# A change to a kernel

A Trainium2 kernel in raw Bass. Each change is traced through the code before it is run; then its result is given, and at the end why.

## The inputs

From the reference program:

~~~python
D_MODEL = 1024
BATCH = 1
SEQ = 1024
DEPTH = 2
CHUNK = 64
Q_BLOCK = 128
CONV_K = 4
EPS = 1e-6
GLA_HEADS = 4
GLA_DK = 64
GLA_DV = 128
GLA_QK = GLA_HEADS * GLA_DK
GLA_WIDTH = GLA_HEADS * GLA_DV
GLA_GATE_RANK = 16
GLA_GATE_TEMP = 16.0
DIFF_HEADS = 4
DIFF_DH = 64
DIFF_DV = 2 * DIFF_DH
DIFF_QK = DIFF_HEADS * 2 * DIFF_DH
DIFF_WIDTH = DIFF_HEADS * DIFF_DV
MIX_WIDTH = GLA_WIDTH + DIFF_WIDTH
GLA_CONV_WIDTH = 2 * GLA_QK + GLA_WIDTH
SPLIT_SIZES = (GLA_QK, GLA_QK, GLA_WIDTH, GLA_GATE_RANK, GLA_WIDTH,
               DIFF_QK, DIFF_QK, DIFF_WIDTH, DIFF_WIDTH)
IN_WIDTH = 2 * GLA_QK + 2 * GLA_WIDTH + GLA_GATE_RANK + 2 * DIFF_QK + 2 * DIFF_WIDTH
DEPTH_2 = 1
MLA_HEADS = 8
MLA_Q_LORA = 256
MLA_KV_LORA = 128
MLA_NOPE_DIM = 64
MLA_ROPE_DIM = 32
MLA_V_DIM = 64
ROPE_THETA = 10000.0
SC_DIM = 256
SC_WIDTH = 3
SSD_HEADS = 4
SSD_HEAD_DIM = 64
SSD_GROUPS = 2
SSD_STATE = 128
SSD_CONV_WIDTH = 4
SSD_CHUNK = 128
FFN_DIM = 2816
FFN_CONV_WIDTH = 3
NORM_EPS = 1e-6
def setup_inputs(seed=0):
    out = dict(first_inputs(seed))
    for name, value in second_inputs(seed + 1).items():
        if name != "x":
            out[name + "_2"] = value
    return out
def setup_inputs(seed=0):
    import zlib
    import numpy as np
    out = dict(_drawn_inputs(seed))
    spreads = {}
    factors = {'norm_g': 5.982,
     'b_gk': 8.0,
     'gla_norm_g': 8.0,
     'qn_g': 8.0,
     'kn_g': 8.0,
     'lam_q1': 5.635,
     'lam_k1': 4.347,
     'lam_q2': 4.485,
     'lam_k2': 5.793,
     'diff_norm_g': 8.0,
     'norm_mix_post_2': 28.408,
     'norm_ffn_pre_2': 20.184,
     'norm_ffn_post_2': 40.248,
     'mla_q_norm_2': 8.0,
     'mla_kv_norm_2': 8.0,
     'ssd_conv_b_2': 25.193,
     'ssd_d_2': 62.608,
     'ssd_norm_2': 37.64,
     'ffn_conv_b_2': 19.897,
     'ssd_dt_bias_2': 8.0,
     'ssd_a_log_2': 5.022}
    for name, (base, spread) in spreads.items():
        noise = np.random.default_rng([zlib.crc32(name.encode()), seed]).standard_normal(out[name].shape)
        drawn = base * np.exp(spread * noise) if base else spread * noise
        out[name] = __import__('jax').numpy.asarray(drawn.astype(out[name].dtype))
    for name, factor in factors.items():
        out[name] = (out[name] * factor).astype(out[name].dtype)
    return out
~~~

## The kernel

This version passes the check below. Parts that the changes do not touch are left out, as marked.

~~~python
import math
from contextlib import ExitStack
import concourse.bass as bass
from concourse import mybir
F32 = mybir.dt.float32
F32R = mybir.dt.float32r
BF16 = mybir.dt.bfloat16
I32 = mybir.dt.int32
ACT = mybir.ActivationFunctionType
ALU = mybir.AluOpType
AX_X = mybir.AxisListType.X
P = 128
S = 1024
D = 1024
NT = S // P
# ... lines 16 to 24 left out
GLA_H, GLA_DK, GLA_DV, RANK = 4, 64, 128, 16
GLA_QK, GLA_W = GLA_H * GLA_DK, GLA_H * GLA_DV
# ... lines 27 to 51 left out
    def mark(self, ins):
        ins.then_inc(self.sem, 1)
        self.n += 1
        return self.n
    def settle(self):
        self.eng.wait_ge(self.sem, self.n)
# ... lines 58 to 66 left out
        block = ctx.enter_context(nc.Block())
# ... lines 68 to 88 left out
        block = ctx.enter_context(nc.Block())
# ... lines 90 to 103 left out
def load_columns(nc, m, stage, rows, cols, extra_dma=(), after=None):
    n = max(r + c for r, c, _, _, _ in rows)
    with ExitStack() as ctx:
# ... lines 107 to 109 left out
        block = ctx.enter_context(nc.Block())
        @block.gpsimd
        def _(pool):
            pool.memset(buf[:, :], 0.0).then_inc(s_zero, 1)
        @block.sync
        def _(sp):
            sp.wait_ge(s_zero, 1)
            for r, c, w, o, src in rows:
                sp.dma_start(buf[r:r + c, o:o + w], src).then_inc(s_rows, 16)
            for dst, src in extra_dma:
                sp.dma_start(dst, src, allow_slow_non_contiguous=True).then_inc(s_extra, 16)
            if extra_dma:
                sp.wait_ge(s_extra, 16 * len(extra_dma))
        @block.tensor
        def _(pe):
            pe.wait_ge(s_rows, 16 * len(rows))
            nc.tensor.transpose(m.ps[:, 0, 0:P], buf[:, :], m.ident[:, :]).then_inc(s_turned, 1)
        @block.vector
        def _(dve):
            dve.wait_ge(s_turned, 1)
            nc.vector.tensor_copy(cols, m.ps[:, 0, 0:n]).then_inc(s_cols, 1)
def stage_norm(nc, m, stage, x, gain, shift):
    with ExitStack() as ctx:
        s_act, s_r, s_xn, s_turned, s_f, s_hi, s_lo, s_dve = semaphores(
            nc, ctx, m, stage, "act r xn turned f hi lo dve")
        junk = ctx.enter_context(nc.sbuf_tensor(f"{stage}_junk", [P, D], F32))
        xn = ctx.enter_context(nc.sbuf_tensor(f"{stage}_xn", [P, NT, D], F32))
        f = ctx.enter_context(nc.sbuf_tensor(f"{stage}_f", [P, 2, 512], F32))
        ssq = ctx.enter_context(nc.sbuf_tensor(f"{stage}_ssq", [P, NT], F32))
        r = ctx.enter_context(nc.sbuf_tensor(f"{stage}_r", [P, NT], F32))
        block = ctx.enter_context(nc.Block())
# ... lines 141 to 146 left out
        def _(act):
# ... lines 148 to 159 left out
            for u in range(units):
# ... lines 161 to 163 left out
                if shift:
                    ins = nc.scalar.activation(f[:, u % 2, :], m.ps[:, u % NBANK, :], ACT.Identity,
                                               bias=shift(u % KC), scale=gain(u % KC))
# ... lines 167 to 170 left out
        def _(dve):
            for i in range(NT):
                dve.wait_ge(s_r, i // 4 + 1)
                nc.vector.tensor_scalar(xn[:, i, :], x[:, i, :], r[:, i:i + 1], None, ALU.mult).then_inc(s_xn, 1)
            for u in range(units):
                dve.wait_ge(s_f, u + 1)
                nc.vector.tensor_copy(hi_of(u), f[:, u % 2, :]).then_inc(s_hi, 1)
                dve.wait_ge(s_hi, u + 1)
                nc.vector.tensor_tensor(lo_of(u), f[:, u % 2, :], hi_of(u).bitcast(F32),
                                        ALU.subtract).then_inc(s_lo, 1)
# ... lines 181 to 198 left out
def stage_project(nc, m, stage, jobs, lhs_hi, lhs_lo, act_unit, dve_unit, evac_by, extra="", setup=None,
                  raws=1, pe_before=None, pe_job=None, pool_job=None, sp_before=None, act_before=None, dve_before=None, pool_before=None,
                  act_after=None, dve_after=None, sp_after=None):
    with ExitStack() as ctx:
# ... lines 203 to 206 left out
        q.free, q.mm = s_free, s_mm
# ... lines 208 to 211 left out
        block = ctx.enter_context(nc.Block())
# ... lines 213 to 225 left out
        def hi(act, t):
# ... lines 227 to 230 left out
            nc.scalar.activation(m.w_hi[:, t % 2, 0:w], raw[:, t % raws, 0:w], ACT.Copy).then_inc(s_hi, 1)
# ... lines 232 to 271 left out
        def _(dve):
            if dve_before:
                dve_before(dve, q)
            for t, job in enumerate(jobs):
                for g, u in enumerate(job.units, first[t]):
                    if "V" in evac_by(job):
                        dve_unit(dve, q, g, job, u, psum(g, job))
            if dve_after:
                dve_after(dve, q)
        @block.tensor
        def _(pe):
            if pe_before:
                pe_before(pe, q)
            for t, job in enumerate(jobs):
# ... lines 286 to 290 left out
                for g, (a, b) in enumerate(job.units, first[t]):
# ... lines 292 to 294 left out
                    for c in range(job.chunks):
                        a_hi, a_lo = job.lhs(c) if job.lhs else (lhs_hi[:, c, :], lhs_lo[:, c, :])
                        if job.kind == "F":
                            toks = slice(512 * b, 512 * b + 512)
# ... lines 299 to 301 left out
                        else:
                            toks = slice(P * a, P * a + P)
# ... lines 304 to 311 left out
class ConvTiles:
# ... lines 313 to 321 left out
    def act(self, act, q, g, n, half, psum):
# ... lines 323 to 326 left out
        nc.scalar.activation(q.u[:, n % 2, pad + 512 * half:pad + 512 * half + 512], psum,
                             ACT.Copy).then_inc(q.free[g % NBANK], 1)
    def silu(self, act, q, n):
        act.wait_ge(q.extra["conv"], n + 1)
        bias = self.bias_col(n) if self.bias_col else 0.0
        self.nc.scalar.activation(self.out(n), q.cv[:, n % 2, :], ACT.Silu, bias=bias).then_inc(q.extra["silu"], 1)
# ... lines 333 to 355 left out
        block = ctx.enter_context(nc.Block())
        n = 2 * D // WCOLS
        @block.sync
        def _(sp):
            for t in range(n):
                if t >= nbuf:
                    sp.wait_ge(s_mm, t - nbuf + 1)
                sp.dma_start(raw[:, t % nbuf], wtile(w_ada, WCOLS * t, WCOLS)).then_inc(s_raw[t % nbuf], 16)
        @block.tensor
        def _(pe):
            for t in range(n):
                pe.wait_ge(s_raw[t % nbuf], 16 * (t // nbuf + 1))
                for sub in range(2):
                    col = 2 * t + sub
                    for c in range(KC):
                        mm = nc.tensor.matmul(m.ps[:, 0, col:col + 1], raw[:, t % nbuf, c, P * sub:P * sub + P],
                                              m.cact[:, c:c + 1], start=(c == 0), stop=(c == KC - 1))
                mm.then_inc(s_mm, 1)
# ... lines 374 to 385 left out
def stage_gla_project(nc, m, w_in, feat, glr, z):
    jobs = [Job("conv", wtile(w_in, WCOLS * j, WCOLS), KC, WCOLS, "F") for j in range(4)]
    jobs += [Job("z", wtile(w_in, C_GLR + ZCOLS * j, ZCOLS), KC, ZCOLS, "T") for j in range(3)]
    conv = ConvTiles(nc, CONV_K, lambda n, j: m.cols[:, m.C_CONV + 8 * j + n:m.C_CONV + 8 * j + n + 1], None,
                     lambda n: feat[:, n, :])
    nconv = 8
    def act_unit(act, q, g, job, u, psum):
# ... lines 393 to 402 left out
        lo = ZCOLS * j - RANK
        if j == 0:
            nc.scalar.activation(glr[:, i, :], psum[:, 0:RANK], ACT.Copy)
        a = RANK if j == 0 else 0
# ... lines 407 to 412 left out
                  setup=lambda ctx, q: conv.setup(ctx, q, "glap"), dve_before=conv.pads)
def stage_gla(nc, m, feat, glr, z, mix, w_gk, b_gk):
    pairs = GLA_H // 2
    with ExitStack() as ctx:
        (s_w, s_turn, s_kv, s_glr, s_gate, s_abs, s_act, s_la, s_suf, s_dec, s_kd, s_u, s_st, s_o, s_sq, s_r,
         s_y, s_yt, s_mix, s_dve, s_init) = semaphores(
            nc, ctx, m, "gla", "w turn kv glr gate abs act la suf dec kd u st o sq r y yt mix dve init")
        def sb(name, shape):
# ... lines 421 to 437 stand in the diff
            sp.dma_start(bgk[:, :], b_gk).then_inc(s_w, 16)
        @block.tensor
        def _(pe):
            def turn(i):
                toks = slice(P * i, P * i + P)
# ... lines 443 to 453 stand in the diff
                    pe.wait_ge(s_w, 32)
                if i >= 1:
                    pe.wait_ge(s_la, i)
                nc.tensor.matmul(ps[:, 2, 0:GLA_QK], glrT[:, i % 2, :], wgk[:, :], start=True, stop=False)
                nc.tensor.matmul(ps[:, 2, 0:GLA_QK], m.ones[0:1, :], bgk[:, :], start=False,
                                 stop=True).then_inc(s_gate, 1)
            def decays(i):
                pe.wait_ge(s_la, i + 1)
                if i >= 1:
                    pe.wait_ge(s_dec, 2 * i)
                nc.tensor.matmul(ps[:, 3, 0:GLA_QK], m.suffix16[:, :], la[:, i % 2, :], start=True, stop=True)
                for p in range(pairs):
                    mm = nc.tensor.matmul(ps[:, 3, 256 + 2 * p:258 + 2 * p], la[:, i % 2, P * p:P * p + P],
                                          m.chunk16[:, :], start=True, stop=True)
                mm.then_inc(s_suf, 1)
            def states(i):
                pe.wait_ge(s_kd, i + 1)
                pe.wait_ge(s_kv, 2 * i + 2)
                if i >= 1:
                    pe.wait_ge(s_st, 4 * i)
                for c in range(2):
# ... lines 475 to 481 stand in the diff
            def outputs(i):
                pe.wait_ge(s_st, 4 * (i + 1))
                if i >= 1:
                    pe.wait_ge(s_y, i)
                for c in range(2):
                    toks = slice(P * i + 64 * c, P * i + 64 * c + 64)
                    for h in range(GLA_H):
                        rows = slice(64 * (h % 2), 64 * (h % 2) + 64)
                        mm = nc.tensor.matmul(ps[64 * c:64 * c + 64, 6 + h % 2, P * (h // 2):P * (h // 2) + P],
                                              feat[rows, h // 2, toks], state[rows, (2 * i + c) % 4, h // 2, :],
                                              start=True, stop=True)
# ... lines 493 to 540 stand in the diff
                own.mark(nc.scalar.activation(r[:, b, :], ssq[:, b, :], ACT.Ln, bias=m.eps[:, 0:1],
                                              scale=1.0 / (GLA_DK * GLA_DV)))
# ... lines 543 to 573 stand in the diff
                    n = 2 * i + c
                    if n >= 4:
                        dve.wait_ge(s_o, (n - 4) // 2 + 1)
                    if n:
                        dve.wait_ge(s_st, 2 * n)
# ... lines 579 to 586 stand in the diff
                for h in range(GLA_H):
                    ins = nc.vector.scalar_tensor_tensor(out=y[:, b, P * h:P * h + P], in0=o_of(h),
# ... lines 589 to 594 stand in the diff
    def act_unit(act, q, g, job, u, psum):
        t, i = jobs.index(job), u[0]
        cols = slice(WCOLS * (t % 2), WCOLS * (t % 2) + WCOLS)
        act.wait_ge(q.mm, g + 1)
        dst = v if job.tag == "v" else z
        nc.scalar.activation(dst[:, i, cols], psum, ACT.Copy if job.tag == "v" else ACT.Silu).then_inc(
            q.free[g % NBANK], 1)
    def dve_unit(dve, q, g, job, u, psum):
# ... lines 603 to 607 left out
def stage_qk_norm(nc, m, qk):
    G = 16
    with ExitStack() as ctx:
        s_sq, s_red, s_r, s_act, s_n, s_t, s_hi, s_f, s_lo = semaphores(
            nc, ctx, m, "qkn", "sq red r act n t hi f lo")
        def sb(name, shape):
            return ctx.enter_context(nc.sbuf_tensor("qkn_" + name, shape, F32))
        sq, ssq, r, f = sb("sq", [P, 1, 1024]), sb("ssq", [P, NT, G]), sb("r", [P, NT, G]), sb("f", [P, 2, 512])
        block = ctx.enter_context(nc.Block())
# ... lines 617 to 623 left out
        def hi(act, u):
# ... lines 625 to 627 left out
            nc.scalar.activation(f[:, u % 2, :].rearrange("p (h t) -> p h t", h=4), bank(u), ACT.Copy,
                                 scale=gain(u)).then_inc(s_f, 1)
        @block.gpsimd
        def _(pool):
            for i in range(NT):
                if i >= 1:
                    pool.wait_ge(s_red, i)
                pool.tensor_tensor(sq[:, 0, :], qk[:, i, :], qk[:, i, :], ALU.mult).then_inc(s_sq, 1)
        @block.scalar
        def _(act):
            act.preload_act_table_set(LN_EXP)
            own = Count(act, s_act)
            for i in range(NT):
                act.wait_ge(s_red, i + 1)
                own.mark(nc.scalar.activation(r[:, i, :], ssq[:, i, :], ACT.Ln, bias=m.eps[:, 0:1],
                                              scale=1.0 / DIFF_DH))
                own.settle()
                nc.scalar.activation(r[:, i, :], r[:, i, :], ACT.Exp, scale=-0.5).then_inc(s_r, 1)
# ... lines 646 to 650 left out
        def _(dve):
# ... lines 652 to 658 left out
            for i in range(NT):
                dve.wait_ge(s_sq, i + 1)
                nc.vector.tensor_reduce(ssq[:, i, :], sq[:, 0, :].rearrange("p (g d) -> p g d", d=DIFF_DH), AX_X,
# ... lines 662 to 671 left out
        def _(pe):
            for i in range(NT):
# ... lines 674 to 676 left out
                for u in (2 * i, 2 * i + 1):
                    for h in range(4):
                        mm = nc.tensor.transpose(m.ps[:, u % NBANK, P * h:P * h + P],
                                                 qk[:, i, 512 * (u % 2) + P * h:512 * (u % 2) + P * h + P],
                                                 m.ident[:, :])
                mm.then_inc(s_t, 1)
def stage_diff_attention(nc, m, v, z, mix):
    H = DIFF_H
    steps = [(i, h) for i in range(NT) for h in range(H)]
    n_steps = len(steps)
    with ExitStack() as ctx:
        (s_s, s_max, s_neg, s_p, s_l, s_c, s_comb, s_pt, s_ptc, s_o, s_osq, s_v, s_rr, s_y, s_yt, s_mix,
         s_dve, s_act, s_ptd) = semaphores(
            nc, ctx, m, "att", "s max neg p l c comb pt ptc o osq v rr y yt mix dve act ptd")
        def sb(name, shape):
            return ctx.enter_context(nc.sbuf_tensor("att_" + name, shape, F32))
# ... lines 693 to 698 left out
        ps = m.ps
        block = ctx.enter_context(nc.Block())
        def s_of(mp, W):
            return ps[:, 2 * mp:2 * mp + 2, :].rearrange("p b n -> p (b n)")[:, 0:W]
        def o_of(n):
            return ps[:, 6 + n % 2, 0:P]
        @block.tensor
        def _(pe):
            def scores(n):
                i, h = steps[n]
                W = P * (i + 1)
# ... lines 710 to 726 left out
            def turned(n):
# ... lines 728 to 731 left out
                if n >= 6 and (n - 3) % H == H - 1:
                    pe.wait_ge(s_mix, (n - 3) // H + 1)
# ... lines 734 to 737 left out
            def values(n):
                i, h = steps[n]
                pe.wait_ge(s_ptc, n + 1)
                if n >= 2:
                    pe.wait_ge(s_y, n - 1)
                for j in range(i + 1):
                    mm = nc.tensor.matmul(o_of(n), pT[:, n % 2, P * j:P * j + P], v[:, j, P * h:P * h + P],
                                          start=(j == 0), stop=(j == i))
                mm.then_inc(s_o, 1)
            def turn_y(i):
                pe.wait_ge(s_y, H * (i + 1))
                pe.wait_ge(s_ptc, min(H * i + 6, n_steps))
                for h in range(H):
                    mm = nc.tensor.transpose(ps[:, 4, P * h:P * h + P], y[:, i % 2, P * h:P * h + P], m.ident[:, :])
                mm.then_inc(s_yt, 1)
# ... lines 753 to 764 left out
        def _(dve):
            own = Count(dve, s_dve)
            def maxima(n):
                W = P * (steps[n][0] + 1)
# ... lines 769 to 784 left out
            def empty(n):
                W = P * (steps[n][0] + 1)
# ... lines 787 to 813 left out
        def _(act):
            act.preload_act_table_set(LN_EXP)
            own = Count(act, s_act)
            def exps(n):
                W, b = P * (steps[n][0] + 1), n % 4
                for mp in range(2):
# ... lines 820 to 824 left out
                    nc.scalar.activation(p[:, n % 2, mp, 0:W], s_of(mp, W), ACT.Exp, bias=nb[:, b, mp:mp + 1],
                                         accum_out=l[:, b, mp:mp + 1]).then_inc(s_p, 1)
            def norm(n):
# ... lines 828 to 831 left out
                own.mark(nc.scalar.activation(osq[:, :], o_of(n), ACT.Square, scale=rl[:, b, 0:1],
                                              accum_out=rr[:, b, 0:1]))
                own.settle()
                own.mark(nc.scalar.activation(rr[:, b, 1:2], rr[:, b, 0:1], ACT.Ln, bias=m.eps[:, 0:1],
                                              scale=1.0 / DIFF_DV))
                own.settle()
                nc.scalar.activation(rr[:, b, 2:3], rr[:, b, 1:2], ACT.Exp, scale=-0.5).then_inc(s_rr, 1)
            def empty_y(i):
                act.wait_ge(s_yt, i + 1)
                nc.scalar.activation(mix[:, 4:8, P * i:P * i + P], ps[:, 4, :].rearrange("p (h t) -> p h t", h=4),
                                     ACT.Copy, scale=m.diffg[:, 0:1]).then_inc(s_mix, 1)
# ... lines 843 to 853 left out
def split_mix(nc, m, mix, chunks):
    def act_before(act, q):
        for n, c in enumerate(chunks):
            nc.scalar.activation(m.hT_hi[:, c, :], mix[:, c, :], ACT.Copy).then_inc(q.extra["mhi"], 1)
# ... lines 858 to 865 left out
def stage_out_gated(nc, m, w_out, w_ada, b_gate, mix, x, xres):
# ... lines 867 to 869 left out
    def setup(ctx, q):
        q.graw = ctx.enter_context(nc.sbuf_tensor("out_graw", [P, 2, KC, WCOLS], F32))
        q.gate = ctx.enter_context(nc.sbuf_tensor("out_gate", [P, D], F32))
# ... lines 873 to 881 left out
    def pe_before(pe, q):
# ... lines 883 to 890 left out
        pe.wait_ge(q.extra["gate"], 2)
    def dve_before(dve, q):
        dve.wait_ge(q.extra["b"], 16)
        for b in range(2):
            dve.wait_ge(q.extra["gmm"], 2 * b + 2)
            nc.vector.tensor_tensor(q.gate[:, 512 * b:512 * b + 512], m.ps[:, 4 + b, :],
                                    q.bgate[:, 512 * b:512 * b + 512], ALU.add).then_inc(q.extra["gate"], 1)
        dve_mix(dve, q)
        dve.wait_ge(q.extra["gate"], 2)
# ... lines 900 to 915 left out
def stage_rope_tables(nc, m, pos, cos, sin):
# ... lines 917 to 919 left out
    with ExitStack() as ctx:
        s_freq, s_dve, s_ang = semaphores(nc, ctx, m, "rope", "freq dve ang")
        def sb(name, shape):
            return ctx.enter_context(nc.sbuf_tensor("rope_" + name, shape, F32))
        freq, posf, ang = sb("freq", [P, N]), sb("posf", [P, NT]), sb("ang", [P, NT, N])
        turns, red = sb("turns", [P, NT, N]), sb("red", [P, 2, NT, N])
        block = ctx.enter_context(nc.Block())
        @block.gpsimd
        def _(pool):
            for k in range(N):
                pool.memset(freq[:, k:k + 1], ROPE_THETA ** (-2.0 * k / ROPE)).then_inc(s_freq, 1)
# ... lines 931 to 958 left out
        def _(act):
            act.preload_act_table_set(SILU_SIN)
            for k, out in ((0, cos), (1, sin)):
                act.wait_ge(s_ang, k + 1)
                nc.scalar.activation(out, red[:, k, :, :], ACT.Sin)
# ... lines 964 to 1001 left out
        own, b = q.extra["sc"], g % NBANK
# ... lines 1003 to 1031 left out
def stage_ssd(nc, m, yconv, feat, z, dt, rows):
    H, W = SSD_H, SSD_DIM
    with ExitStack() as ctx:
# ... lines 1035 to 1038 left out
        def sb(name, shape):
            return ctx.enter_context(nc.sbuf_tensor("ssd_" + name, shape, F32))
        x0, e0, adt, a = sb("x0", [P, NT, H]), sb("e0", [P, NT, H]), sb("adt", [P, NT, H]), sb("a", [P, H])
        acs, nacs = sb("acs", [P, NT, H]), sb("nacs", [P, NT, H])
        dfs, dte, dec = sb("dfs", [P, NT, H]), sb("dte", [P, NT, H]), sb("dec", [P, NT, H])
# ... lines 1044 to 1048 left out
        junk, ssq, r = sb("junk", [P, W]), sb("ssq", [P, 2]), sb("r", [P, 2])
        f = sb("f", [P, 2, W])
        ps = m.ps
        block = ctx.enter_context(nc.Block())
# ... lines 1053 to 1065 left out
        def _(pool):
            for c in range(2):
                pool.wait_ge(s_chi, c + 1)
                pool.tensor_tensor(m.hT_lo[:, 4 + c, :], yconv[:, c, :], m.hT_hi[:, 4 + c, :].bitcast(F32),
                                   ALU.subtract).then_inc(s_clo, 1)
# ... lines 1071 to 1099 left out
            def turn_y(i):
                pe.wait_ge(s_yn, i + 1)
                if i >= 1:
                    pe.wait_ge(s_f, i)
                for c in range(2):
                    mm = nc.tensor.transpose(ps[:, 6, P * c:P * c + P], y[:, i % 2, P * c:P * c + P], m.ident[:, :])
                mm.then_inc(s_yt, 1)
# ... lines 1107 to 1169 left out
            def norm(i):
                b = i % 2
                act.wait_ge(s_y, i + 1)
                own.settle()
                own.mark(nc.scalar.activation(junk[:, :], y[:, b, :], ACT.Square, accum_out=ssq[:, b:b + 1]))
                own.settle()
                own.mark(nc.scalar.activation(r[:, b:b + 1], ssq[:, b:b + 1], ACT.Ln, bias=m.eps[:, 0:1],
                                              scale=1.0 / W))
                own.settle()
                nc.scalar.activation(r[:, b:b + 1], r[:, b:b + 1], ACT.Exp, scale=-0.5).then_inc(s_r, 1)
# ... lines 1180 to 1270 left out
        def sb(name, shape):
            return ctx.enter_context(nc.sbuf_tensor("lat_" + name, shape, F32))
        junk, ssq, r, kr = sb("junk", [P, QLORA]), sb("ssq", [P, 2, NT]), sb("r", [P, 2, NT]), sb("kr", [P, NT, ROPE])
        t = [sb(f"t{k}", [P, NT, N]) for k in range(4)]
        block = ctx.enter_context(nc.Block())
# ... lines 1276 to 1315 left out
        def _(pe):
            pe.wait_ge(s_k, 2)
            for i in range(NT):
                pe.wait_ge(s_n, 2 * i + 2)
                for c in range(2):
                    nc.tensor.transpose(m.ps[:, i, P * c:P * c + P], cq[:, i, P * c:P * c + P], m.ident[:, :])
                nc.tensor.transpose(m.ps[:, i, 256:384], ckv[:, i, 0:KVLORA], m.ident[:, :])
                nc.tensor.transpose(m.ps[0:ROPE, i, 384:512], kr[:, i, :], m.ident[:, :]).then_inc(s_t, 1)
def stage_mla_up(nc, m, cqT, ckvT, cos, sin, qT, kT, v, w_q, w_kv):
    H, N = MLA_H, ROPE // 2
    with ExitStack() as ctx:
        s_w, s_q, s_qe, s_dve, s_rope, s_qt, s_qte, s_kv, s_kve = semaphores(
            nc, ctx, m, "up", "w q qe dve rope qt qte kv kve")
        def sb(name, shape):
            return ctx.enter_context(nc.sbuf_tensor("up_" + name, shape, F32))
# ... lines 1331 to 1333 left out
        ps = m.ps
        block = ctx.enter_context(nc.Block())
# ... lines 1336 to 1338 left out
        def _(sp):
            sp.dma_start(wq[:, :, :], w_q.rearrange("(c p) n -> p c n", p=P)).then_inc(s_w, 16)
            sp.dma_start(wkv[:, :, :], w_kv.rearrange("p (h n) -> p h n", h=H)).then_inc(s_w, 16)
        @block.tensor
        def _(pe):
# ... lines 1344 to 1352 left out
            for i in range(NT):
                toks = slice(P * i, P * i + P)
# ... lines 1355 to 1414 left out
def stage_mla_attention(nc, m, qT, kT, v):
# ... lines 1416 to 1418 left out
    scale = QK_DIM ** -0.5
    with ExitStack() as ctx:
        (s_s, s_max, s_neg, s_p, s_pt, s_pta, s_ptv, s_o, s_rl, s_y, s_yt, s_f, s_hi, s_lo) = semaphores(
            nc, ctx, m, "mla", "s max neg p pt pta ptv o rl y yt f hi lo")
        def sb(name, shape):
            return ctx.enter_context(nc.sbuf_tensor("mla_" + name, shape, F32))
# ... lines 1425 to 1427 left out
        ps = m.ps
        block = ctx.enter_context(nc.Block())
# ... lines 1430 to 1440 left out
        def _(pe):
# ... lines 1442 to 1464 left out
            def values(n):
                i, h = steps[n]
                emptied(pe, n)
                if n >= 2:
                    pe.wait_ge(s_y, n - 1)
                for j in range(i + 1):
                    mm = nc.tensor.matmul(ps[:, 6 + n % 2, 0:VD], pT[:, n % 2, P * j:P * j + P],
                                          v[:, j, VD * h:VD * h + VD], start=(j == 0), stop=(j == i))
                mm.then_inc(s_o, 1)
            def turn_y(i):
                pe.wait_ge(s_y, H * (i + 1))
                emptied(pe, min(H * (i + 1) + 2, n_steps - 1))
                for c in range(4):
                    mm = nc.tensor.transpose(ps[:, 4, P * c:P * c + P], y[:, i % 2, P * c:P * c + P], m.ident[:, :])
                mm.then_inc(s_yt, 1)
# ... lines 1480 to 1490 left out
        def take(eng, n):
            W = P * (steps[n][0] + 1)
# ... lines 1493 to 1495 left out
            if n % 2:
                nc.scalar.activation(pT[:, 1, 0:W], pt_of(W), ACT.Copy).then_inc(s_pta, 1)
# ... lines 1498 to 1539 left out
        def _(act):
            act.preload_act_table_set(LN_EXP)
            def exps(n):
# ... lines 1543 to 1548 left out
                W = P * (steps[n][0] + 1)
                nc.scalar.activation(p[:, n % 2, 0:W], s_of(n), ACT.Exp, bias=nb[:, c:c + 1], scale=scale,
                                     accum_out=l[:, c:c + 1]).then_inc(s_p, 1)
            def empty_y(i):
                act.wait_ge(s_yt, i + 1)
                if i >= 1:
                    act.wait_ge(s_lo, i)
                nc.scalar.activation(f[:, :], ps[:, 4, :], ACT.Copy).then_inc(s_f, 1)
# ... lines 1557 to 1565 left out
def stage_out_plain(nc, m, w_out, mixed):
    jobs = [Job("out", wtile(w_out, WCOLS * j, WCOLS), KC, WCOLS, "T") for j in range(D // WCOLS)]
    def act_unit(act, q, g, job, u, psum):
        if g % 2 == 1:
            i, c0 = u[0], WCOLS * jobs.index(job)
            act.wait_ge(q.mm, g + 1)
            nc.scalar.activation(mixed[:, i, c0:c0 + WCOLS], psum, ACT.Copy).then_inc(q.free[g % NBANK], 1)
# ... lines 1573 to 1578 left out
def stage_post_norm(nc, m, stage, mixed, x, wrow_src, x_src, dst):
    with ExitStack() as ctx:
        s_w, s_x, s_act, s_r, s_dve, s_new, s_st = semaphores(nc, ctx, m, stage, "w x act r dve new st")
        def sb(name, shape):
            return ctx.enter_context(nc.sbuf_tensor(stage + "_" + name, shape, F32))
        w, junk, ssq, r, t = sb("w", [P, D]), sb("junk", [P, D]), sb("ssq", [P, NT]), sb("r", [P, NT]), sb("t", [P, D])
        block = ctx.enter_context(nc.Block())
        @block.sync
        def _(sp):
            sp.dma_start(w[:, :], wrow_src).then_inc(s_w, 16)
            sp.dma_start(x[:, :, :], x_src.rearrange("(i p) n -> p i n", p=P)).then_inc(s_x, 16)
            for i in range(NT):
                sp.wait_ge(s_new, i + 1)
                sp.dma_start(dst[P * i:P * i + P, :], x[:, i, :]).then_inc(s_st, 16)
            sp.wait_ge(s_st, 16 * NT)
        @block.scalar
        def _(act):
            act.preload_act_table_set(LN_EXP)
            own = Count(act, s_act)
            for i in range(NT):
# ... lines 1599 to 1601 left out
                own.mark(nc.scalar.activation(r[:, i:i + 1], ssq[:, i:i + 1], ACT.Ln, bias=m.eps[:, 0:1],
                                              scale=1.0 / D))
                own.settle()
                nc.scalar.activation(r[:, i:i + 1], r[:, i:i + 1], ACT.Exp, scale=-0.5).then_inc(s_r, 1)
# ... lines 1606 to 1618 left out
def stage_ffn(nc, m, w_up, w_down, y, fcols):
# ... lines 1620 to 1644 left out
    def bias(j, up):
        return tap(j, FFN_K, up)
    def setup(ctx, q):
        def sb(name, shape, dt=F32):
            return ctx.enter_context(nc.sbuf_tensor("ffn_" + name, shape, dt))
# ... lines 1650 to 1653 left out
    def act_unit(act, q, g, job, u, psum):
# ... lines 1655 to 1661 left out
        nc.scalar.activation(q.u[:, up, pad + 512 * half:pad + 512 * half + 512], psum, ACT.Copy).then_inc(
# ... lines 1663 to 1665 left out
        if up == 1 and half == 0:
# ... lines 1667 to 1669 left out
            nc.scalar.activation(q.sg[:, :], q.cv[:, 0, :], ACT.Silu, bias=bias(j, 0)).then_inc(q.extra["silu"], 1)
    def hidden_hi(act, q, j):
# ... lines 1672 to 1674 left out
        nc.scalar.activation(ring[0][:, j % RING, :], q.f[:, :], ACT.Copy).then_inc(q.extra["hhi"], 1)
# ... lines 1676 to 1686 left out
    def dve_unit(dve, q, g, job, u, psum):
        if job.tag[0] == "up":
# ... lines 1689 to 1706 left out
            if up == 1:
# ... lines 1708 to 1711 left out
                nc.vector.scalar_tensor_tensor(out=q.f[:, :], in0=cv, scalar=bias(j, 1), in1=q.sg[:, :], op0=ALU.add,
                                               op1=ALU.mult).then_inc(q.extra["prod"], 1)
            return
        _, grp, half = job.tag
        i, cols = u[0], slice(512 * half, 512 * half + 512)
# ... lines 1717 to 1733 left out
def stage_start(nc, m, x, cT, a):
    with ExitStack() as ctx:
        s_x, s_c, s_t, s_st, s_e = semaphores(nc, ctx, m, "start", "x c t st e")
        crow = ctx.enter_context(nc.sbuf_tensor("crow", [KC, P], F32))
        block = ctx.enter_context(nc.Block())
        @block.sync
        def _(sp):
            sp.dma_start(crow[:, :], a["c"].rearrange("b (c p) -> (b c) p", p=P)).then_inc(s_c, 16)
            sp.dma_start(x[:, :, :], a["x"][0].rearrange("(i p) n -> p i n", p=P)).then_inc(s_x, 16)
            sp.wait_ge(s_x, 16)
            sp.dma_start(a["xres"].rearrange("(i p) n -> p i n", p=P), x[:, :, :]).then_inc(s_st, 16)
            sp.wait_ge(s_st, 16)
        @block.tensor
        def _(pe):
            pe.wait_ge(s_c, 16)
            nc.tensor.transpose(m.ps[:, 0, 0:KC], crow[:, :], m.ident[0:KC, 0:KC]).then_inc(s_t, 1)
        @block.scalar
        def _(act):
            act.wait_ge(s_t, 1)
            nc.scalar.activation(m.cact[:, :], m.ps[:, 0, 0:KC], ACT.Silu)
        @block.vector
        def _(dve):
            nc.vector.memset(m.expl[:, :], 1.0)
            nc.vector.memset(m.ln_eighth[:, :], math.log(0.125))
def stage_layer_scalars(nc, m, rows):
    with ExitStack() as ctx:
        s_dve, s_sum, s_exp = semaphores(nc, ctx, m, "lam", "dve sum exp")
        def sb(name, shape):
            return ctx.enter_context(nc.sbuf_tensor("lam_" + name, shape, F32))
        prod, dot, e, t = sb("prod", [P, 2, 64]), sb("dot", [P, 2]), sb("e", [P, 2]), sb("t", [P, 4])
        block = ctx.enter_context(nc.Block())
        @block.scalar
        def _(act):
            act.wait_ge(s_sum, 2)
            nc.scalar.activation(e[:, :], dot[:, :], ACT.Exp).then_inc(s_exp, 1)
# ... lines 1769 to 1782 left out
            own.mark(nc.vector.tensor_scalar(m.qkg[:, 0:1], m.cols[:, m.C_QN:m.C_QN + 1], DIFF_DH ** -0.5, None,
                                             ALU.mult))
            own.mark(nc.vector.tensor_copy(m.qkg[:, 1:2], m.cols[:, m.C_KN:m.C_KN + 1]))
            dve.wait_ge(s_exp, 1)
            own.mark(nc.vector.tensor_tensor(t[:, 2:3], e[:, 1:2], e[:, 0:1], ALU.subtract))
            own.settle()
            own.mark(nc.vector.tensor_tensor(m.neglam[:, :], t[:, 2:3], t[:, 0:1], ALU.add))
def clear_semaphores(nc, sems):
# ... lines 1791 to 1798 stand in the diff
            return c.enter_context(nc.sbuf_tensor(name, shape, dt))
        m.suffix16, m.chunk16 = sb("suffix16", [P, P]), sb("chunk16", [P, 2])
        m.mask_chunk = sb("mask_chunk", [P, P], BF16)
        build_chunk_constants(nc, m)
        with ExitStack() as c0:
            x = sb("x0", [P, NT, D], c=c0)
            stage_start(nc, m, x, m.cact, a)
        before = len(m.used)
        with nc.Fori(0, DEPTH) as l:
# ... lines 1808 to 1812 left out
            row("norm", m.C_NORM, KC, P, 0, a["norm_g"][l].rearrange("(c p) -> c p", p=P))
# ... lines 1814 to 1830 left out
            with ExitStack() as c1:
                mix = sb("mixA", [P, 8, S], c=c1)
                with ExitStack() as c2:
                    feat, glr = sb("feat", [P, 8, S], c=c2), sb("glr", [P, NT, RANK], c=c2)
                    z = sb("zg", [P, NT, GLA_W], c=c2)
                    stage_gla_project(nc, m, a["w_in"][l], feat, glr, z)
                    stage_gla(nc, m, feat, glr, z, mix, a["w_gk"][l], a["b_gk"][l].rearrange("(c p) -> c p", c=1))
                with ExitStack() as c2:
# ... lines 1839 to 1843 left out
                    stage_diff_attention(nc, m, v, z, mix)
                x = sb("x2", [P, NT, D], c=c1)
                stage_out_gated(nc, m, a["w_out"][l], a["w_ada"][l],
                                a["b_ada"][l, 2 * D:3 * D].rearrange("(c p) -> c p", c=1).to_broadcast([P, D]), mix, x,
                                a["xres"])
            clear_semaphores(nc, m.used[before:])
def build_second(nc, m, a):
    with ExitStack() as ctx:
        def sb(name, shape, dt=F32, c=ctx, side=None):
            return c.enter_context(nc.sbuf_tensor(name, shape, dt, side=side))
# ... lines 1854 to 1875 left out
        with ExitStack() as c3:
            with ExitStack() as latents:
                cqT, ckvT = sb("cqT", [P, 2, S], c=latents, side=RIGHT), sb("ckvT", [P, S], c=latents, side=RIGHT)
                with ExitStack() as c4:
                    cq = sb("cq", [P, NT, QLORA], c=c4, side=RIGHT)
                    ckv = sb("ckv", [P, NT, KVLORA + ROPE], c=c4, side=RIGHT)
                    with ExitStack() as c2:
                        yconv, feat = sb("yconv", [P, 2, S], c=c2), sb("featb", [P, 6, S], c=c2)
                        z, dt = sb("zb", [P, NT, SSD_DIM], c=c2), sb("dtb", [P, NT, SSD_H], c=c2)
                        stage_mixer_project(nc, m, a["w_in_2"][0], yconv, feat, cq, ckv, z, dt)
                        stage_ssd(nc, m, yconv, feat, z, dt, rows)
# ... lines 1887 to 1917 left out
            def _(sp):
                sp.dma_start(x[:, :, :], src.rearrange("(i p) n -> p i n", p=P)).then_inc(s_in, 16)
                sp.wait_ge(s_in, 16)
def build(nc, a, out):
    m = Machine()
    m.used = []
    with ExitStack() as ctx:
        def sb(name, shape, dt=F32):
            return ctx.enter_context(nc.sbuf_tensor(name, shape, dt))
        m.ps = ctx.enter_context(nc.psum_tensor("ps", [P, NBANK, 512], F32))
        m.hT_hi, m.hT_lo = sb("hT_hi", [P, KC, S], F32R), sb("hT_lo", [P, KC, S], F32R)
        m.w_hi, m.w_lo = sb("w_hi", [P, 2, KC * WCOLS], F32R), sb("w_lo", [P, 2, KC * WCOLS], F32R)
        m.ident, m.ones = sb("ident", [P, P]), sb("ones", [P, P])
# ... lines 1931 to 1960 left out
~~~

## The check

Each version is built for the chip and then run in the instruction-level simulator with its race detector on. The run must end, and the outputs must be finite and agree with the reference within bounds. A version can fail by a data race, a semaphore race, a deadlock, NaN or inf, wrong values, a read of memory that it has not written, or a refusal by the build. The simulator fills memory that was never written with NaN and refuses most reads of bytes that still belong to an earlier tile.

## Change 1, to the kernel above

~~~diff
--- before.py
+++ after.py
@@ -421,17 +421,20 @@
             return ctx.enter_context(nc.sbuf_tensor("gla_" + name, shape, F32))
         wgk, bgk = sb("wgk", [RANK, GLA_QK]), sb("bgk", [1, GLA_QK])
         ktok, vtok, glrT = sb("ktok", [P, 2, GLA_QK]), sb("vtok", [P, 2, GLA_W]), sb("glrT", [RANK, 2, P])
-        pre, la, dec = sb("pre", [P, 2, GLA_QK]), sb("la", [P, 2, GLA_QK]), sb("dec", [P, 2, GLA_QK])
+        la, dec = sb("la", [P, 2, GLA_QK]), sb("dec", [P, 2, GLA_QK])
         gexp = sb("gexp", [P, GLA_QK])
         aend = sb("aend", [P, 2, 4])
         kdec = sb("kdec", [P, 2, GLA_QK])
         state = sb("state", [P, 4, pairs, GLA_DV])
-        sq, ssq, r = sb("sq", [P, GLA_DV]), sb("ssq", [P, 2, GLA_H]), sb("r", [P, 2, GLA_H])
+        sq, ssq, r = sb("sq", [P, GLA_H, GLA_DV]), sb("ssq", [P, 2, GLA_H]), sb("r", [P, 2, GLA_H])
         y = sb("y", [P, 2, GLA_W])
         ps = m.ps
         block = ctx.enter_context(nc.Block())
         def o_of(h):
             return ps[:, 6 + h % 2, P * (h // 2):P * (h // 2) + P]
+        def u_of(c, p):
+            return slice(256 * c + P * p, 256 * c + P * p + P)
+        STEPS = range(NT + 3)
         @block.sync
         def _(sp):
             sp.dma_start(wgk[:, :], w_gk).then_inc(s_w, 16)
@@ -443,11 +446,12 @@
                 if i >= 1:
                     pe.wait_ge(s_kv, 2 * i)
                     pe.wait_ge(s_glr, i)
-                for c in range(4):
-                    nc.tensor.transpose(ps[:, 1, P * c:P * c + P], feat[:, 4 + c, toks], m.ident[:, :])
+                nc.tensor.transpose(ps[0:RANK, 0, 256:256 + P], glr[:, i, :], m.ident[:, :])
                 for c in range(2):
                     nc.tensor.transpose(ps[:, 0, P * c:P * c + P], feat[:, 2 + c, toks], m.ident[:, :])
-                nc.tensor.transpose(ps[0:RANK, 0, 256:256 + P], glr[:, i, :], m.ident[:, :]).then_inc(s_turn, 1)
+                for c in range(4):
+                    mm = nc.tensor.transpose(ps[:, 1, P * c:P * c + P], feat[:, 4 + c, toks], m.ident[:, :])
+                mm.then_inc(s_turn, 1)
             def gate(i):
                 pe.wait_ge(s_glr, i + 1)
                 if i == 0:
@@ -475,7 +479,7 @@
                     rows = slice(64 * c, 64 * c + 64)
                     for h in range(GLA_H):
                         mm = nc.tensor.matmul(
-                            ps[64 * (h % 2):64 * (h % 2) + 64, 4 + c, P * (h // 2):P * (h // 2) + P],
+                            ps[64 * (h % 2):64 * (h % 2) + 64, 4, u_of(c, h // 2)],
                             kdec[rows, i % 2, 64 * h:64 * h + 64], vtok[rows, i % 2, P * h:P * h + P],
                             start=True, stop=True)
                 mm.then_inc(s_u, 1)
@@ -493,48 +497,54 @@
                 mm.then_inc(s_o, 1)
             def turn_y(i):
                 pe.wait_ge(s_y, i + 1)
+                if i >= 1:
+                    pe.wait_ge(s_mix, i)
                 for h in range(GLA_H):
-                    mm = nc.tensor.transpose(ps[:, 2, P * h:P * h + P], y[:, i % 2, P * h:P * h + P], m.ident[:, :])
+                    mm = nc.tensor.transpose(ps[:, 5, P * h:P * h + P], y[:, i % 2, P * h:P * h + P], m.ident[:, :])
                 mm.then_inc(s_yt, 1)
-            turn(0)
-            for i in range(NT):
-                if i >= 1:
-                    pe.wait_ge(s_mix, i)
-                gate(i)
-                decays(i)
-                states(i)
-                if i + 1 < NT:
-                    turn(i + 1)
-                outputs(i)
-                turn_y(i)
+            for n in STEPS:
+                if n < NT:
+                    turn(n)
+                if 0 <= n - 1 < NT:
+                    decays(n - 1)
+                if n < NT:
+                    gate(n)
+                if 0 <= n - 2 < NT:
+                    outputs(n - 2)
+                if n >= 3:
+                    turn_y(n - 3)
+                if 0 <= n - 1 < NT:
+                    states(n - 1)
         @block.scalar
         def _(act):
             act.preload_act_table_set(LN_EXP)
             own = Count(act, s_act)
-            for i in range(NT):
-                b = i % 2
+            def values(i):
                 act.wait_ge(s_turn, i + 1)
                 if i >= 2:
                     act.wait_ge(s_u, i - 1)
-                nc.scalar.activation(vtok[:, b, :], ps[:, 1, :], ACT.Copy).then_inc(s_kv, 1)
-                act.wait_ge(s_gate, i + 1)
-                if i >= 1:
-                    act.wait_ge(s_la, i)
-                own.mark(nc.scalar.activation(gexp[:, :], ps[:, 2, 0:GLA_QK], ACT.Abs))
-                own.settle()
-                own.mark(nc.scalar.activation(gexp[:, :], gexp[:, :], ACT.Exp, scale=-1.0))
-                own.settle()
-                nc.scalar.activation(gexp[:, :], gexp[:, :], ACT.Ln, bias=1.0).then_inc(s_abs, 1)
+                nc.scalar.activation(vtok[:, i % 2, :], ps[:, 1, :], ACT.Copy).then_inc(s_kv, 1)
+            def decays(i):
                 act.wait_ge(s_suf, i + 1)
                 if i >= 2:
                     act.wait_ge(s_kd, i - 1)
                     act.wait_ge(s_st, 4 * (i - 1))
-                nc.scalar.activation(dec[:, b, :], ps[:, 3, 0:GLA_QK], ACT.Exp).then_inc(s_dec, 1)
-                nc.scalar.activation(aend[:, b, :], ps[:, 3, 256:260], ACT.Exp).then_inc(s_dec, 1)
+                nc.scalar.activation(dec[:, i % 2, :], ps[:, 3, 0:GLA_QK], ACT.Exp).then_inc(s_dec, 1)
+                nc.scalar.activation(aend[:, i % 2, :], ps[:, 3, 256:260], ACT.Exp).then_inc(s_dec, 1)
+            def gate(i):
+                act.wait_ge(s_gate, i + 1)
+                if i >= 1:
+                    act.wait_ge(s_la, i)
+                own.mark(nc.scalar.activation(gexp[:, :], ps[:, 2, 0:GLA_QK], ACT.Abs))
+                own.settle()
+                own.mark(nc.scalar.activation(gexp[:, :], gexp[:, :], ACT.Exp, scale=-1.0))
+                own.settle()
+                nc.scalar.activation(gexp[:, :], gexp[:, :], ACT.Ln, bias=1.0).then_inc(s_abs, 1)
+            def norm(i):
+                b = i % 2
                 act.wait_ge(s_o, i + 1)
                 for h in range(GLA_H):
-                    own.settle()
-                    own.mark(nc.scalar.activation(sq[:, :], o_of(h), ACT.Square, accum_out=ssq[:, b, h:h + 1]))
+                    own.mark(nc.scalar.activation(sq[:, h, :], o_of(h), ACT.Square, accum_out=ssq[:, b, h:h + 1]))
                 own.settle()
                 if i >= 2:
                     act.wait_ge(s_y, i - 1)
@@ -543,31 +553,51 @@
                 own.settle()
                 nc.scalar.activation(r[:, b, :], r[:, b, :], ACT.Exp, scale=-0.5,
                                      bias=m.ln_eighth[:, 0:1]).then_inc(s_r, 1)
+            def empty_y(i):
                 act.wait_ge(s_yt, i + 1)
-                nc.scalar.activation(mix[:, 0:4, P * i:P * i + P], ps[:, 2, :].rearrange("p (h t) -> p h t", h=4),
+                nc.scalar.activation(mix[:, 0:4, P * i:P * i + P], ps[:, 5, :].rearrange("p (h t) -> p h t", h=4),
                                      ACT.Copy, scale=m.cols[:, m.C_GLAG:m.C_GLAG + 1]).then_inc(s_mix, 1)
+            for n in STEPS:
+                if n < NT:
+                    values(n)
+                if 0 <= n - 1 < NT:
+                    decays(n - 1)
+                if n < NT:
+                    gate(n)
+                if 0 <= n - 2 < NT:
+                    norm(n - 2)
+                if n >= 3:
+                    empty_y(n - 3)
         @block.vector
         def _(dve):
             own = Count(dve, s_dve)
             own.mark(nc.vector.memset(state[:, 3, :, :], 0.0))
             own.settle()
-            for i in range(NT):
+            def keys(i):
                 b = i % 2
                 dve.wait_ge(s_turn, i + 1)
                 if i >= 2:
                     dve.wait_ge(s_gate, i - 1)
                 nc.vector.tensor_copy(glrT[:, b, :], ps[0:RANK, 0, 256:256 + P]).then_inc(s_glr, 1)
+                if i >= 2:
+                    dve.wait_ge(s_kd, i - 1)
                 nc.vector.tensor_copy(ktok[:, b, :], ps[:, 0, 0:GLA_QK]).then_inc(s_kv, 1)
+            def decayed(i):
+                b = i % 2
+                dve.wait_ge(s_dec, 2 * i + 1)
+                dve.wait_ge(s_kv, 2 * i + 2)
+                if i >= 2:
+                    dve.wait_ge(s_u, i - 1)
+                nc.vector.tensor_tensor(kdec[:, b, :], ktok[:, b, :], dec[:, b, :], ALU.mult).then_inc(s_kd, 1)
+            def log_gate(i):
+                b = i % 2
                 dve.wait_ge(s_abs, i + 1)
                 if i >= 2:
                     dve.wait_ge(s_suf, i - 1)
                 nc.vector.scalar_tensor_tensor(out=la[:, b, :], in0=ps[:, 2, 0:GLA_QK], scalar=0.0, in1=gexp[:, :],
                                                op0=ALU.min, op1=ALU.subtract).then_inc(s_la, 1)
-                dve.wait_ge(s_dec, 2 * i + 1)
-                dve.wait_ge(s_kv, 2 * i + 2)
-                if i >= 2:
-                    dve.wait_ge(s_u, i - 1)
-                nc.vector.tensor_tensor(kdec[:, b, :], ktok[:, b, :], dec[:, b, :], ALU.mult).then_inc(s_kd, 1)
+            def states(i):
+                b = i % 2
                 dve.wait_ge(s_dec, 2 * i + 2)
                 dve.wait_ge(s_u, i + 1)
                 for c in range(2):
@@ -579,8 +609,10 @@
                     for p in range(pairs):
                         nc.vector.scalar_tensor_tensor(
                             out=state[:, n % 4, p, :], in0=state[:, (n - 1) % 4, p, :],
-                            scalar=aend[:, b, 2 * p + c:2 * p + c + 1], in1=ps[:, 4 + c, P * p:P * p + P],
+                            scalar=aend[:, b, 2 * p + c:2 * p + c + 1], in1=ps[:, 4, u_of(c, p)],
                             op0=ALU.mult, op1=ALU.add).then_inc(s_st, 1)
+            def normed(i):
+                b = i % 2
                 dve.wait_ge(s_r, i + 1)
                 if i >= 2:
                     dve.wait_ge(s_yt, i - 1)
@@ -589,6 +621,17 @@
                                                          scalar=r[:, b, h:h + 1], in1=z[:, i, P * h:P * h + P],
                                                          op0=ALU.mult, op1=ALU.mult)
                 ins.then_inc(s_y, 1)
+            for n in STEPS:
+                if n < NT:
+                    keys(n)
+                if 0 <= n - 1 < NT:
+                    decayed(n - 1)
+                if n < NT:
+                    log_gate(n)
+                if 0 <= n - 2 < NT:
+                    normed(n - 2)
+                if 0 <= n - 1 < NT:
+                    states(n - 1)
 def stage_diff_project(nc, m, w_in, qk, v, z):
     jobs = [Job(tag, wtile(w_in, c0 + WCOLS * j, WCOLS), KC, WCOLS, "T")
             for tag, c0 in (("q", C_DQ), ("k", C_DK), ("v", C_DV), ("z", C_DZ)) for j in range(2)]
@@ -1791,8 +1834,24 @@
     with nc.Block() as block:
         @block.gpsimd
         def _(pool):
-            for s in sems:
+            for s in sems[0::5]:
                 pool.sem_clear(s)
+        @block.sync
+        def _(sp):
+            for s in sems[1::5]:
+                sp.sem_clear(s)
+        @block.scalar
+        def _(act):
+            for s in sems[2::5]:
+                act.sem_clear(s)
+        @block.vector
+        def _(dve):
+            for s in sems[3::5]:
+                dve.sem_clear(s)
+        @block.tensor
+        def _(pe):
+            for s in sems[4::5]:
+                pe.sem_clear(s)
 def build_first(nc, m, a):
     with ExitStack() as ctx:
         def sb(name, shape, dt=F32, c=ctx):
~~~

### Trace

1. Hunks in order.
 - Buffers: `pre` goes. `sq` becomes [P, 4, 128]. `u_of` and `STEPS` (n = 0..10) are new.
 - `turn`: `glr` is transposed first, and `s_turn` moves to the last bank 1 transpose.
 - PE `states`: banks 4 and 5 become bank 4 alone, columns 256c + 128p.
 - `turn_y`: bank 2 becomes bank 5, with a new `s_mix` wait.
 - PE, ACT and DVE loops are skewed: gates at n, decays and states at n-1, outputs and norm at n-2, turning y at n-3.
 - ACT `norm`: one `sq` slice per head, with the settles between heads gone.
 - DVE `keys`: a new `s_kd` wait. DVE `states` reads bank 4 through `u_of`.
 - `clear_semaphores`: the clears are split over five engines.

2. Space and names. `pre` freed 2048 B per partition and `sq` grows from 512 to 2048 B, so the net is -512 B. No printed line uses `pre`; `log_gate` reads `ps[:, 2, 0:GLA_QK]`. `u_of(1, 1)` is 384:512, inside the bank.

3. Can the skew deadlock?
 - n = 0: PE runs turn(0), then gate(0) waits `s_glr` 1 from keys(0). ACT's gate(0) raises `s_abs`, and log_gate(0) raises `s_la` to 1.
 - n = 1: turn(1) needs `s_kv` 2 and `s_glr` 1, both from step 0. PE decays(0) needs `s_la` 1. ACT decays(0) brings `s_dec` to 2, decayed(0) brings `s_kd` to 1, gate(1) needs `s_glr` 2 from keys(1), and PE states(0) gives `s_u` 1. DVE states(0) brings `s_st` to 4.
 - n = 5: outputs(3) needs `s_st` 16 from DVE states(3) at step 4, and `s_y` 3 from normed(2) at step 4. turn_y(2) needs `s_y` 3 and `s_mix` 2, the latter from empty_y(1) at step 4. PE states(4) needs `s_kd` 5, which decayed(4) gives before DVE reaches log_gate(5).
 - n = 10: only turn_y(7) and empty_y(7) remain. `s_y` 8 came from normed(7) at step 9, `s_mix` 7 from step 9.
 Every wait points to an earlier step or an earlier function of its own step, so no cycle is found.

4. `s_kv` has two incrementing engines. Could a fast ACT meet a wait that is meant for DVE? values(i) and keys(i) both need turn(i), which needs `s_kv` 2i. Before turn(i+1), only 2i+2 increments can exist. The later waits for 2i+2 in decayed(i) and PE states(i) therefore name exactly both copies of i.

5. Double buffers under the longer lag.
 - `ktok[b]`: keys(i) overwrites what decayed(i-2) read; `dve.wait_ge(s_kd, i - 1)` covers it.
 - `vtok[b]`: `s_u` at i-1 covers PE states(i-2).
 - `kdec[b]`: the same count in decayed.
 - `la[b]`: `s_suf` at i-1 covers PE decays(i-2).
 - `dec` and `aend`: `s_kd` at i-1 and `s_st` at 4(i-1).
 - `glrT[b]`: `s_gate` at i-1.
 - `y[b]`: `s_yt` at i-1.

6. The `state` ring has four slots while outputs lag by one more step. For i = 3, DVE writes slots 6%4 = 2 and 7%4 = 3. The last readers on PE were outputs(1), with slots 2 and 3. The wait is `s_o` >= (6-4)//2+1 = 2, which is outputs(0) and outputs(1). outputs(2) reads slots 0 and 1. The update for n = 6 reads slot 1 after `s_st` 12. This holds.

7. Removed settles in `norm`. The four Squares write different `sq` slices and different `ssq` columns, and `own.settle()` precedes the Ln. The next norm's writes come behind that settle too. `r[b]` is reused after `s_y` >= i-1, behind the DVE reader. No overlap is left.

8. Banks between engines.
 - Bank 0 is guarded by `s_glr` and `s_kv`, bank 1 by `s_kv`.
 - Bank 2 holds only the gate: Abs, then DVE behind `s_abs`, then PE behind `s_la`.
 - Bank 3 is guarded by `s_dec`.
 - Bank 5 alternates PE and ACT by `s_yt` and `s_mix`.
 - Banks 6 and 7: the Squares come before `s_r`, DVE before `s_y`, and PE waits `s_y` i.
 - Bank 4: DVE reads behind `s_u`, and PE states(i) waits `s_st` 4i.

9. Banks within PE. In `states`, `rows = slice(64 * c, 64 * c + 64)` selects the contraction partitions of `kdec` and `vtok`. So c = 0 uses row tile 0 and c = 1 uses row tile 64. Formerly the destination was `4 + c`, a different bank for each row tile. Now it is `ps[64 * (h % 2):64 * (h % 2) + 64, 4, u_of(c, h // 2)]`, bank 4 for both.
 The order is c0h0, c0h1, c0h2, c0h3, c1h0, and so on. c0h2 writes partitions 0-63, columns 128-255, from array rows 0-63. c0h3 writes partitions 64-127, columns 128-255, from the same rows. c1h0 writes partitions 0-63, columns 256-383, from array rows 64-127. c1h1 writes partitions 64-127 of bank 4 directly after it.

10. Is c1h1 kept off c0h3, or c1h0 off c0h2 and c0h3? The eight matmuls have no wait between them, and only the last carries `s_u`. The Trainium skill's TensorE page states that matmuls in different row tiles run concurrently, starting about 4 ns apart, though they complete in order. Its PSUM page says that different row tiles may not access one bank at the same time, that software must order them, and that 4 or more fp32 columns into one bank and quadrant raise a collision. Here there are 128 columns. Disjoint columns do not help, since one bank and quadrant is the unit.

11. Does `outputs` have the same trouble? There `rows` follows h % 2 and the bank is `6 + h % 2`, so each row tile has its own bank. Unchanged code keeps the pairing that `states` has lost. The written bits are no added fault: every matmul here has `start=True, stop=True` and accumulates nothing.

12. `turn`'s new order. keys waits `s_turn`, now on the last bank 1 transpose. PE matmuls complete in program order, so the bank 0 results have landed by then.

13. Semaphore clears. `sems[0::5]` to `sems[4::5]` cover each index once. They sit in their own Block, as the pool's clears did. How a Block closes is not printed, but the dependence on it is the same for any clearing engine.

14. Weighing. The skewed schedule, the rings and the semaphore counts hold. The one fault is bank 4 written from row tiles 0 and 64 with nothing between, at every i from 0 to 7. The forecast is a PSUM bank conflict between matmuls of `states`, met first at states(0). The doubt is whether the race detector follows row tiles inside the PE queue. If it does not, the values are right and the version passes.

Verdict before the run: it fails with a data race (chance of passing: 42 in 100).

### Result

The version failed with a data race.

~~~text
PsumBankConflict: PSUM bank conflict (core 0): PE WRITE(ps) and the earlier PE WRITE(ps) both use PSUM bank 4, partitions 0-31, and nothing orders them: the earlier instruction is PE instruction #1178 and engine PE is only synchronized with PE instructions through #1173. PSUM collision: two Tensor Engine matmuls from different row tiles (stationary operands at SBUF partitions 0 and 64, tiling mode 64x64) write the same PSUM bank quadrant (partitions 0-63 and 0-63) without ordering. The PE array runs different row tiles of one tiling mode concurrently; on trn2 this is NRT error 1004 (PSUM_COLLISION) at 4 or more fp32 columns per matmul and silently wrong sums at 1-2 columns.
Prior Instruction I-2081 :  PE Matmult out=[dt.float32@ps_set+2176:[[4096, 64], [1, 128]]] in=[dt.float32@gla_vtok_set+256:[[1024, 64], [1, 128]], dt.float32@gla_kdec_set+128:[[512, 64], [1, 64]]] start_tensor_calc=True stop_tensor_calc=True tile_size=(64, 64) tile_position=(0, 0) 
Current Instruction I-2083 :  PE Matmult out=[dt.float32@ps_set+2304:[[4096, 64], [1, 128]]] in=[dt.float32@gla_vtok_set+65536:[[1024, 64], [1, 128]], dt.float32@gla_kdec_set+32768:[[512, 64], [1, 64]]] start_tensor_calc=True stop_tensor_calc=True tile_size=(64, 64) tile_position=(64, 0) 
~~~

## Trying a fix

Steps 9 and 10 found this: #1178 (I-2081) is c0h3 at tile_position (0, 0), I-2083 is c1h1 at (64, 0). Both write 64 partitions of bank 4, and PE is synchronized only through #1173. A wait must separate the halves, because bank 5 now belongs to `turn_y`.

~~~diff
--- before.py
+++ after.py
@@ -478,4 +478,6 @@
                 for c in range(2):
                     rows = slice(64 * c, 64 * c + 64)
+                    if c:
+                        pe.wait_ge(s_u, 2 * i + 1)
                     for h in range(GLA_H):
                         mm = nc.tensor.matmul(
@@ -483,5 +485,5 @@
                             kdec[rows, i % 2, 64 * h:64 * h + 64], vtok[rows, i % 2, P * h:P * h + P],
                             start=True, stop=True)
-                mm.then_inc(s_u, 1)
+                    mm.then_inc(s_u, 1)
             def outputs(i):
                 pe.wait_ge(s_st, 4 * (i + 1))
@@ -523,5 +525,5 @@
                 act.wait_ge(s_turn, i + 1)
                 if i >= 2:
-                    act.wait_ge(s_u, i - 1)
+                    act.wait_ge(s_u, 2 * (i - 1))
                 nc.scalar.activation(vtok[:, i % 2, :], ps[:, 1, :], ACT.Copy).then_inc(s_kv, 1)
             def decays(i):
@@ -588,5 +590,5 @@
                 dve.wait_ge(s_kv, 2 * i + 2)
                 if i >= 2:
-                    dve.wait_ge(s_u, i - 1)
+                    dve.wait_ge(s_u, 2 * (i - 1))
                 nc.vector.tensor_tensor(kdec[:, b, :], ktok[:, b, :], dec[:, b, :], ALU.mult).then_inc(s_kd, 1)
             def log_gate(i):
@@ -600,5 +602,5 @@
                 b = i % 2
                 dve.wait_ge(s_dec, 2 * i + 2)
-                dve.wait_ge(s_u, i + 1)
+                dve.wait_ge(s_u, 2 * i + 2)
                 for c in range(2):
                     n = 2 * i + c
~~~

Each half's last matmul raises `s_u`, and c = 1 waits for 2i+1, so all of c = 0 has landed first. The next i is held by `s_st`. Every reader of `s_u` is rescaled: 2(i-1) before `vtok` and `kdec` are reused, 2i+2 before DVE reads. The added PE wait counts earlier PE work, so it cannot deadlock. The remaining doubt is a fault hidden behind the first, perhaps in the five-engine semaphore clears. Chance of passing: 86 in 100.

The patched version passed the check.

The pass, in simulation and not on a chip, bears out the patch: the wait cures the conflict and keeps bank 4, giving up the overlap of the two row tiles. The try says "c0h3" and "c1h1", but offsets 128 and 32768 into `kdec` mean c0h2 and c1h0. Nor is its "must" true: a second bank would serve, with the turned `y` moved elsewhere behind suitable waits.

## Why change 1 failed

The rule is in the Trainium skill's PSUM page: different row tiles may not access one bank at the same time, and software must order them. Disjoint columns do not separate them. Before the change, `4 + c` gave each row tile its own bank, so the eight matmuls of `states` needed no wait between them.

A chip would be at risk too: with 128 columns per matmul, message and page both give error 1004.

The trace in hindsight. The forecast was right. Step 10 decided it, on the pairing that step 9 laid out, and of the pairs it asks about, c1h0 against c0h2 is the one in the message. The recounts of the 512 B saving, the ring wait of 2 for n = 6 and the column ranges hold. The result settles the doubt of step 14: the detector does follow row tiles inside the PE queue. Step 13 rested on how a Block closes, which is not printed; the patched version keeps the five-way clear and the skewed loops, and the check accepts both.

To carry over. When PSUM outputs are packed into fewer banks, work out the row tile of each matmul from the start partition of its stationary operand, and check that two row tiles of one tiling mode with no wait or explicit drain between them never write one bank and quadrant, even at disjoint columns.
